# A change to a kernel

A Trainium2 kernel in Tile. Each change is traced through the code before it is run; then its result is given, and at the end why.

## The inputs

From the reference program:

~~~python
D_MODEL = 1024
BATCH = 1
SEQ = 256
DEPTH = 2
GRID_W = 64
CTX_LEN = 256
WIN_H = 8
WIN_W = 16
HD_A = 64
H_A = D_MODEL // 2 // HD_A
H_B = 4
DV_B = D_MODEL // 2 // H_B
DK_B = DV_B // 2
MLSTM_CHUNK = 64
HD_C = 128
H_C = D_MODEL // HD_C
KV_C = max(H_C // 4, 1)
Q_BLOCK = 128
ROPE_THETA = 10000.0
N_EXPERTS = 16
N_GROUPS = 4
EXP_PER_GROUP = N_EXPERTS // N_GROUPS
TOP_K = 2
D_FF_EXPERT = D_MODEL // 2
N_EVEN = (DEPTH + 1) // 2
N_ODD = DEPTH // 2
D_MIX = H_A * HD_A + H_B * DV_B
SIZES_EVEN = (H_A * HD_A, H_A * HD_A, H_A * HD_A,
              H_B * DK_B, H_B * DK_B, H_B * DV_B, H_B * DV_B, 4 * H_B)
D_IN_EVEN = sum(SIZES_EVEN)
SIZES_ODD = (H_C * HD_C, KV_C * HD_C, KV_C * HD_C)
D_IN_ODD = sum(SIZES_ODD)
EPS = 1e-6
NEG_BIG = -1e30
kernel_name = "hybrid_natten_mlstm_gqa_moe_prefix"
_drawn_inputs = setup_inputs
def setup_inputs(seed: int = 0) -> dict:
    key = jax.random.key(seed)
    ks = jax.random.split(key, 32)
    D = D_MODEL
    def nrm(k, shape, scale):
        return jax.random.normal(k, shape, jnp.float32) * scale
    i_b = nrm(ks[13], (N_EVEN, 2, H_B), 0.1)
    f_b = 3.0 + 3.0 * jax.random.uniform(ks[14], (N_EVEN, 2, H_B), jnp.float32)
    mlstm_gate_b = jnp.stack([i_b[:, 0], f_b[:, 0], i_b[:, 1], f_b[:, 1]], axis=1).reshape(N_EVEN, 4 * H_B)
    return {
        "x": nrm(ks[0], (BATCH, SEQ, D), 1.0),
        "c": nrm(ks[1], (BATCH, D), 1.0),
        "ctx": nrm(ks[2], (BATCH, CTX_LEN, D), 1.0),
        "c_ctx": nrm(ks[3], (D,), 1.0),
        "ada_w": nrm(ks[4], (DEPTH, D, 6 * D), 0.5 * D ** -0.5),
        "ada_b": nrm(ks[5], (DEPTH, 6 * D), 0.02),
        "norm_mix_g": 1.0 + nrm(ks[6], (DEPTH, D), 0.05),
        "norm_ffn_g": 1.0 + nrm(ks[7], (DEPTH, D), 0.05),
        "even_w_in": nrm(ks[8], (N_EVEN, D, D_IN_EVEN), D ** -0.5),
        "even_w_out": nrm(ks[9], (N_EVEN, D_MIX, D), D_MIX ** -0.5),
        "na_q_norm_g": 1.0 + nrm(ks[10], (N_EVEN, HD_A), 0.05),
        "na_k_norm_g": 1.0 + nrm(ks[11], (N_EVEN, HD_A), 0.05),
        "na_rpb": nrm(ks[12], (N_EVEN, H_A, 2 * WIN_H - 1, 2 * WIN_W - 1), 0.02),
        "mlstm_gate_b": mlstm_gate_b,
        "mlstm_norm_g": 1.0 + nrm(ks[15], (N_EVEN, H_B * DV_B), 0.05),
        "odd_w_in": nrm(ks[16], (N_ODD, D, D_IN_ODD), D ** -0.5),
        "odd_w_out": nrm(ks[17], (N_ODD, H_C * HD_C, D), (H_C * HD_C) ** -0.5),
        "gqa_q_norm_g": 1.0 + nrm(ks[18], (N_ODD, HD_C), 0.05),
        "gqa_k_norm_g": 1.0 + nrm(ks[19], (N_ODD, HD_C), 0.05),
        "router_w": nrm(ks[20], (D, N_EXPERTS), D ** -0.5),
        "router_b": nrm(ks[21], (N_EXPERTS,), 0.01),
        "exp_w1": nrm(ks[22], (DEPTH, N_EXPERTS, D, D_FF_EXPERT), D ** -0.5),
        "exp_w3": nrm(ks[23], (DEPTH, N_EXPERTS, D, D_FF_EXPERT), D ** -0.5),
        "exp_w2": nrm(ks[24], (DEPTH, N_EXPERTS, D_FF_EXPERT, D), D_FF_EXPERT ** -0.5),
    }
def setup_inputs(seed=0):
    import zlib
    import numpy as np
    out = dict(_drawn_inputs(seed))
    spreads = {}
    factors = {'na_q_norm_g': 8.0,
     'na_k_norm_g': 8.0,
     'na_rpb': 31.159,
     'mlstm_norm_g': 3.077,
     'gqa_q_norm_g': 8.0,
     'gqa_k_norm_g': 8.0}
    for name, (base, spread) in spreads.items():
        noise = np.random.default_rng([zlib.crc32(name.encode()), seed]).standard_normal(out[name].shape)
        drawn = base * np.exp(spread * noise) if base else spread * noise
        out[name] = __import__('jax').numpy.asarray(drawn.astype(out[name].dtype))
    for name, factor in factors.items():
        out[name] = (out[name] * factor).astype(out[name].dtype)
    return out
~~~

## The kernel

This version passes the check below. Parts that the changes do not touch are left out, as marked.

~~~python
import math
from contextlib import ExitStack
import concourse.bass as bass
import concourse.tile as tile
from concourse import mybir
F32 = mybir.dt.float32
F32R = mybir.dt.float32r
I32 = mybir.dt.int32
AF = mybir.ActivationFunctionType
OP = mybir.AluOpType
AX = mybir.AxisListType
PSUM = bass.MemoryType.PSUM
DRAM = bass.MemoryType.DRAM
P = 128
D = 1024
J = D // P
L = 256
S = 256
T = L + S
# ... lines 20 to 22 left out
H_C, HD_C, KV_C = 8, 128, 2
NE = 16
F = 512
EPS = 1e-6
NEG = -1e30
CAP, HALF = 128, 64
# ... lines 29 to 75 left out
def _model(tc, nc, ctx, A, out, dbg):
    V, SC, PE, GP, SY = nc.vector, nc.scalar, nc.tensor, nc.gpsimd, nc.sync
# ... lines 78 to 84 left out
    def wt_(shape, tag, dt=F32):
        pool = cur["late"] if tag in cur.get("lt", ()) else cur["wk"]
        return pool.tile(shape, dt, tag=tag, name=tag, bufs=cur["wb"].get(tag, 1))
# ... lines 88 to 103 left out
    def wtile(src, a, c, pool=None, t=None):
# ... lines 105 to 127 left out
    slots = const.tile([P, P], F32, name="slots")
    GP.iota(slots, pattern=[[1, P]], base=0, channel_multiplier=0, allow_small_or_imprecise_dtypes=True)
# ... lines 130 to 132 left out
    V.tensor_scalar(ident, jp, 0.0, None, op0=OP.is_equal)
# ... lines 134 to 139 left out
    V.tensor_scalar(home, pidx, float(T), None, op0=OP.add)
# ... lines 141 to 144 left out
    V.tensor_scalar(tri, jp, 0.0, None, op0=OP.is_gt)
    maskf = const.tile([P, P], F32, name="maskf")
    V.tensor_scalar(maskf, jp, 0.0, NEG, op0=OP.is_lt, op1=OP.mult)
    maskb = const.tile([P, P], F32, name="maskb")
    V.tensor_scalar(maskb, jp, 0.0, NEG, op0=OP.is_gt, op1=OP.mult)
# ... lines 150 to 157 left out
        V.tensor_scalar(x, src, mul, EPS, op0=OP.mult, op1=OP.add)
# ... lines 159 to 178 left out
    def square_sum(quads, j, tag, held=None):
# ... lines 180 to 195 left out
        n, nb = T, NB
# ... lines 197 to 205 left out
    def ada_tiles(l, g, pool=None):
        src = A["ada_w"][l].rearrange("(j p) c -> p j c", p=P)
        for k in range(J):
            yield wtile(src[:, k:k + 1, g * 2048:(g + 1) * 2048], 1, 2048, pool)
    def ada_group(l, g, tag="ad", tiles=None):
# ... lines 211 to 217 left out
        for v in range(2):
            src = pt.rearrange("p jj (v h r) -> p v h jj r", v=2, h=2)[:, v, :, :, 0:2]
            dst = mod[l][:, 2 * g + v].rearrange("p (h jj) m -> p h jj m", h=2)
# ... lines 221 to 227 left out
    def splitw(w, eng=V):
        a, b = w.shape[1:] if len(w.shape) == 3 else (1, w.shape[1])
        both = []
# ... lines 231 to 233 left out
        hi, lo = both
        SC.copy(hi, w)
        eng.tensor_tensor(lo, w, hi.bitcast(F32), op=OP.subtract)
# ... lines 237 to 242 left out
    def moe_shift(l, lat0, pool, tag, B2):
# ... lines 244 to 258 left out
        lp = pt_([P, nm * J * NE], tag)
        PE.matmul(lp, lhsT=ones, rhs=prod, start=True, stop=True)
        V.tensor_reduce(lgb, lp.rearrange("p (m j e) -> p m e j", m=nm, j=J), axis=AX.X, op=OP.add)
        yield brow, lgb
    def moe_front(l, lat0, A2, pool):
        n0 = lat0 * L
        n, nm = T - n0, 2 - lat0
        nb = n // P
# ... lines 267 to 270 left out
        def step(j):
# ... lines 272 to 291 left out
        def finish(rt, put_row, brow, lgb, counts=None):
# ... lines 293 to 297 left out
            rs = rt.tile([P, nb], F32, name="rs")
            rsqrt(rs, tp[:, :, 0], 1.0 / D, [P, nb])
# ... lines 300 to 306 left out
            R = lambda name, k=NE: rt.tile([P, nb, k], F32, name=name)
            g4 = [P, nb, 4, 4]
            v4 = lambda t: t.rearrange("p b (g e) -> p b g e", g=4)
            score, sel, t0, t1 = R("score"), R("sel"), R("t0"), R("t1")
            for b in range(nb):
                V.scalar_tensor_tensor(t1[:, b, :], tp[:, b, 32:32 + NE], rs[:, b:b + 1], lgb[:, b * P // L, :],
# ... lines 313 to 317 left out
            V.tensor_tensor(sel, score, rb[:, None, :].to_broadcast([P, nb, NE]), op=OP.add)
            rank, gs, grank = R("rank"), R("gs", 4), R("grank", 4)
            msk, pos, wts = R("msk"), R("pos"), R("wts")
            def ranks(dst, src, x, name):
                d = rt.tile([P, x, 4, 4], F32, name="d" + name)
                s4 = [P, x, 4, 4]
                V.tensor_tensor(d, src[:, :, None, :].to_broadcast(s4), src[:, :, :, None].to_broadcast(s4), op=OP.subtract)
                V.tensor_tensor(d, d, below[:, None].to_broadcast(s4), op=OP.is_gt)
                V.tensor_reduce(dst, d, axis=AX.X, op=OP.add)
            m4 = lambda t: t.rearrange("p b (g e) -> p (b g) e", g=4)
            ranks(m4(rank), m4(sel), 4 * nb, "e")
            V.scalar_tensor_tensor(t0, rank, 2.0, sel, op0=OP.is_lt, op1=OP.mult)
            V.tensor_reduce(gs, v4(t0), axis=AX.X, op=OP.add)
# ... lines 331 to 333 left out
            V.scalar_tensor_tensor(v4(msk), v4(rank), 2.0, grank[:, :, :, None].to_broadcast(g4), op0=OP.is_lt, op1=OP.mult)
            mx = R("mx", 1)
            pp = pt_([P, nb, NE], "t")
            for c in range(nb - 1):
                PE.matmul(pp[:, c + 1:, :], lhsT=ones, rhs=msk[:, c:c + 1, :].to_broadcast([P, nb - 1 - c, NE]),
# ... lines 339 to 342 left out
            V.tensor_scalar(t0, msk, -1e6, 1e6, op0=OP.mult, op1=OP.add)
            V.tensor_tensor(t1, score, msk, op=OP.mult)
            V.tensor_reduce(mx, t1, axis=AX.X, op=OP.add)
            V.reciprocal(mx, mx)
            V.tensor_tensor(pos, pp, t0, op=OP.add)
            V.tensor_tensor(wts, t1, mx.to_broadcast([P, nb, NE]), op=OP.mult)
            rows_half(1)
            return pos, wts, msk
        return step, finish
# ... lines 352 to 361 stand in the diff
        V.tensor_tensor(perm, rank[:, None, :].to_broadcast(sq_), slots[:, 0:DYN, None].to_broadcast(sq_), op=OP.is_equal)
        V.tensor_tensor(ahead, perm, slots[:, None, FIX:NE].to_broadcast(sq_), op=OP.mult)
        V.tensor_reduce(byrank, ahead, axis=AX.X, op=OP.add)
# ... lines 365 to 379 stand in the diff
        V.tensor_reduce(lst[:, 0, :], le, axis=AX.X, op=OP.add)
        V.tensor_tensor(le, le, ext[:, None, :].to_broadcast(sq_), op=OP.mult)
        V.tensor_reduce(lst[:, 1, :], le, axis=AX.X, op=OP.add)
        V.tensor_tensor(lst[:, 2, :], slots[:, 0:NX], lst[:, 1, :], op=OP.subtract)
        V.tensor_tensor(le, slots[:, None, 0:NE].to_broadcast(sq_), lst[:, 0, :, None].to_broadcast(sq_), op=OP.is_equal)
        V.tensor_tensor(le, le, cap[:, None, :].to_broadcast(sq_), op=OP.mult)
# ... lines 386 to 393 stand in the diff
                A["exp_w2"][l].rearrange("e (p j) d -> e p j d", p=P))
    below = const.tile([P, 4, 4], F32, name="below")
    V.tensor_tensor(below, slots[:, None, 0:4].to_broadcast([P, 4, 4]), slots[:, 0:4, None].to_broadcast([P, 4, 4]), op=OP.is_lt)
    V.tensor_scalar(below, below, -1.2e-38, None, op0=OP.mult)
    BIG = 6
    BLOCKS = [(0,), (1,), (8, 9), (2,), (3,), (10, 11), (4,), (5,), (12, 13), (6,), (7,), (14, 15)]
    class Stream:
        def __init__(self):
            self.w, self.ctl, self.reg, self.loaded = experts(0), None, {}, {}
            up = lambda i: [(l, x, q) for x in range(2) for q in range(2) for l in BLOCKS[i]]
            down = lambda i: [(l, 2, q) for q in range(2) for l in BLOCKS[i]]
            self.todo = [k for i in range(FIX) for k in up(i)] + [k for i in range(FIX) for k in down(i)]
            for i in range(FIX, len(BLOCKS) + 1):
                self.todo += (up(i) if i < len(BLOCKS) else []) + (down(i - 1) if i > FIX else [])
        def load(self):
            l, x, q = self.todo.pop(0)
            w = self.w[x]
            if l < FIX:
                src = w[l]
            else:
                if l not in self.reg:
                    c = NX + 1 + l
                    self.reg[l] = nc.values_load(self.ctl[0:1, c:c + 1], engines=[mybir.EngineType.SP], min_val=0, max_val=NE - 1)
                src = w[bass.ds(self.reg[l], 1)].rearrange("o p j f -> p (o j) f")
            m = 4 if x < 2 else 2
            self.loaded[l, x, q] = wtile(src[:, m * q:m * q + m, :], m, 2048 // m)
        def take(self, *key):
            while key not in self.loaded:
                self.load()
            return self.loaded[key]
    def moe_rows(finish, shift, rows, yacc, fst, st, rt, ahead1, stream):
        yr = None
        n, nb = T, NB
        w1, w3, w2 = experts(0)
        halves = {}
        def put_row(b, i, tp, r, shift):
            if i == 0:
                halves[b] = wt_([P, D], "xg")
# ... lines 432 to 438 left out
        cn = pt_([P, NE], "pj")
        def counts(msk):
            for b in range(nb):
                PE.matmul(cn, lhsT=ones, rhs=msk[:, b, :], start=(b == 0), stop=(b == nb - 1))
        pos, wts, msk = finish(rt, put_row, *shift, counts)
# ... lines 444 to 451 left out
        aux = rt.tile([P, nb, NE, 4], F32R, name="aux")
        lpos, lwts = rt.tile([P, nb, NE], F32, name="lpos"), rt.tile([P, nb, NE], F32, name="lwts")
        GP.memset(aux[:, :, :, 3].bitcast(F32), 0.0)
        def put_aux(aux, pos, wts):
            m = pos.shape[-1]
            SC.copy(aux[:, :, :, 1], wts)
            V.tensor_tensor(aux[:, :, :, 2], wts, aux[:, :, :, 1].bitcast(F32), op=OP.subtract)
            V.tensor_tensor(aux[:, :, :, 0], pcol[:, :, None].to_broadcast([P, nb, m]), pos, op=OP.subtract)
        put_aux(aux[:, :, 0:FIX], pos[:, :, 0:FIX], wts[:, :, 0:FIX])
# ... lines 461 to 478 left out
        ahead, source = [], parts()
        def part():
            while len(ahead) <= LOOK and None not in ahead:
                ahead.append(next(source, None))
            return ahead.pop(0)
        def one_hot(i):
            ls = BLOCKS[i]
            m = len(ls)
            src = (pos if i < FIX else lpos)[:, :, ls[0]:ls[0] + m, None]
            oh = wt_([P, nb, P], "oh", F32R)
            V.tensor_tensor(oh.rearrange("p b (l r) -> p b l r", l=m), slots[:, None, None, 0:P // m].to_broadcast([P, nb, m, P // m]),
                            src.to_broadcast([P, nb, m, P // m]), op=OP.is_equal)
            return oh
        def slot_rows(oh, auxcol, idx, we, m=1):
            tb = pt_([P, 4 * m], "ad")
            for b in range(nb):
                PE.matmul(tb, lhsT=oh[:, b], rhs=auxcol(b), start=(b == 0), stop=(b == nb - 1))
            for i in range(m):
                s = slice(P // m * i, P // m * (i + 1))
                V.tensor_scalar(idx[s], tb[s, 4 * i:4 * i + 1], home[s], None, op0=OP.add)
                V.tensor_reduce(we[s], tb[s, 4 * i + 1:4 * i + 3], axis=AX.X, op=OP.add)
            return tb
        def way_back(ohs, back):
            bp = pt_([P, T], "pj")
            for b in range(nb):
                PE.transpose(bp[:, b * P:(b + 1) * P], ohs[:, b].bitcast(F32), ident)
            SC.copy(back, bp)
        def gather(idx, tag="xg"):
            xg = wt_([P, D], tag)
            GP.indirect_dma_start(out=xg, out_offset=None, in_=rows[:, :],
                                  in_offset=bass.IndirectOffsetOnAxis(ap=idx[:, :1], axis=0))
            return xg
        def scatter(ys, idx):
            GP.indirect_dma_start(out=yacc[:, :], out_offset=bass.IndirectOffsetOnAxis(ap=idx[:, :1], axis=0),
                                  in_=ys, in_offset=None, compute_op=OP.add)
        def table(i):
            l, m = BLOCKS[i][0], len(BLOCKS[i])
            IDX[i], WE[i] = wt_([P, 1], "idx", I32), wt_([P, 1], "we")
            oh = one_hot(i)
            tb = slot_rows(oh, lambda b: aux[:, b, l:l + m, :], IDX[i], WE[i], m)
            if m == 2:
                IDX2[i] = wt_([HALF, 1], "idx2", I32)
                V.tensor_tensor(IDX2[i], tb[HALF:, 4:5], home[HALF:], op=OP.add)
            if i:
                XG[i] = gather(IDX[i])
# ... lines 524 to 531 left out
        def x_turn(i):
            if is_small(i):
                XH[i] = wt_([P, J, P], "xh")
            else:
                XH[i], XL[i] = wt_([P, J, P], "xh", F32R), wt_([P, J, P], "xl", F32R)
# ... lines 537 to 541 left out
        def x_first(oh):
            XH[0], XL[0] = wt_([P, J, P], "xh", F32R), wt_([P, J, P], "xl", F32R)
            for h in range(2):
                xt = pt_([P, 4, P], "a")
                for j in range(4):
                    for b in range(nb):
                        PE.matmul(xt[:, j, :], lhsT=halves[b][:, (4 * h + j) * P:(4 * h + j + 1) * P], rhs=oh[:, b].bitcast(F32),
                                  start=(b == 0), stop=(b == nb - 1))
                if h == 0:
                    SC.activation(nothing, xt[:, 0, 0:1], AF.Silu)
                done = x_split(0, h, xt)
            return done
        def two_halves(out, lhsT, rhs, start, stop):
            with_last = PE.matmul(out[HALF:], lhsT=lhsT[:, HALF:], rhs=rhs[1], start=start, stop=stop)
            with tc.issue_after(with_last.ins):
                PE.matmul(out[0:HALF], lhsT=lhsT[:, 0:HALF], rhs=rhs[0], start=start, stop=stop)
        def up(i):
            H13[i] = []
            for x in range(2):
                h_ = pt_([P, F], "o")
# ... lines 562 to 570 left out
                for kk in range(4):
                    hi, lo = part()
                    for k in (2 * kk, 2 * kk + 1):
                        PE.matmul(h_, lhsT=XH[i][:, k, :], rhs=hi[:, k % 2, :], start=(k == 0), stop=False)
                        PE.matmul(h_, lhsT=XH[i][:, k, :], rhs=lo[:, k % 2, :], start=False, stop=False)
                        PE.matmul(h_, lhsT=XL[i][:, k, :], rhs=hi[:, k % 2, :], start=False, stop=(k == J - 1))
        def silu_product(ac, h1, h3):
            chunks = lambda t: t.rearrange("p (q k) -> p k q", k=4)
            a = ac.rearrange("p (k q) -> p k q", k=4)
            SC.activation(a, chunks(h1), AF.Silu)
            V.tensor_tensor(a, a, chunks(h3), op=OP.mult)
        def gated(i):
            AC[i] = wt_([P, F], "ac")
# ... lines 584 to 596 left out
        def down_(i):
# ... lines 598 to 600 left out
            for k in range(4):
                if is_small(i):
                    ws = [stream.take(l, 2, k // 2)[:, k % 2, :] for l in BLOCKS[i]]
                else:
                    hi, lo = part()
                for c in range(2):
# ... lines 607 to 610 left out
                    PE.matmul(yp[c], lhsT=AH[i][:, k, :], rhs=hi[:, s], start=(k == 0), stop=False)
                    PE.matmul(yp[c], lhsT=AH[i][:, k, :], rhs=lo[:, s], start=False, stop=False)
                    PE.matmul(yp[c], lhsT=AL[i][:, k, :], rhs=hi[:, s], start=False, stop=(k == 3))
                yield
            if i in DIR:
                Y[i] = wt_([P, D], "ys" if i < DIR[-1] else "xh", F32R), wt_([P, D], "xg", F32R)
# ... lines 617 to 620 left out
            elif is_small(i):
                ys = [wt_([P, D], "ys")[0:HALF] for _ in range(2)]
                for c in range(2):
                    s = slice(c * 512, (c + 1) * 512)
                    SC.activation(ys[0][:, s], yp[c][0:HALF], AF.Copy, scale=WE[i][0:HALF])
                    V.tensor_tensor(ys[1][:, s], yp[c][HALF:], WE[i][HALF:, 0:1].to_broadcast([HALF, 512]), op=OP.mult)
                scatter(ys[0], IDX[i][0:HALF])
                scatter(ys[1], IDX2[i])
            else:
                ys = wt_([P, D], "ys")
                for c in range(2):
                    SC.activation(ys[:, c * 512:(c + 1) * 512], yp[c], AF.Copy, scale=WE[i])
                scatter(ys, IDX[i])
            yield
        def residual0(j, ps):
            for m in range(2):
                s = slice(m * L, (m + 1) * L)
                V.scalar_tensor_tensor(XT[:, j, s], ps[:, s], mod[0][:, 5, j, m:m + 1], XT[:, j, s], op0=OP.mult, op1=OP.add)
        oh0 = table(0)
# ... lines 640 to 666 stand in the diff
            V.tensor_copy(px, pos[:, :, bass.ds(e, 1)].rearrange("p b o -> p (b o)"))
            V.tensor_scalar(px, px, off, None, op0=OP.subtract)
            wx = fb.tile([P, nb], F32, name="wx0")
            V.tensor_copy(wx, wts[:, :, bass.ds(e, 1)].rearrange("p b o -> p (b o)"))
            axx = fb.tile([P, nb, 1, 4], F32R, name="axx")
            V.memset(axx.bitcast(F32), 0.0)
            put_aux(axx, px[:, :, None], wx[:, :, None])
            idx, we = fb.tile([P, 1], I32, name="idxf"), fb.tile([P, 1], F32, name="wef")
            ohs = wt_([P, nb, P], "oh", F32R)
            V.tensor_tensor(ohs, slots[:, None, :].to_broadcast([P, nb, P]), px[:, :, None].to_broadcast([P, nb, P]), op=OP.is_equal)
            slot_rows(ohs, lambda b: axx[:, b, 0, :], idx, we)
# ... lines 678 to 684 stand in the diff
                    PE.transpose(xt[:, j, :], xg[:, (4 * i + j) * P:(4 * i + j + 1) * P], ident)
                V.tensor_copy(xs[:, 4 * i:4 * i + 4], xt)
            hh = []
            for wsrc in (w1, w3):
                src = wsrc[bass.ds(e, 1)].rearrange("o p j f -> p (o j) f")
# ... lines 690 to 696 stand in the diff
                        PE.matmul(h_, lhsT=xs[:, k, :], rhs=w[:, i, :], start=(k == 0), stop=(k == J - 1))
            ac = wt_([P, F], "ac")
            silu_product(ac, *hh)
            at = pt_([P, 4, P], "pj")
            for k in range(4):
                PE.transpose(at[:, k, :], ac[:, k * P:(k + 1) * P], ident)
            as_ = wt_([P, 4, P], "ah")
            V.tensor_copy(as_, at)
# ... lines 705 to 711 stand in the diff
                              start=(k == 0), stop=(k == 3))
            ys = wt_([P, D], "ys")
            SC.activation(ys[:, 0:512], yp[0], AF.Copy, scale=we)
            V.tensor_scalar(ys[:, 512:], yp[1], we, None, op0=OP.mult)
            for j in range(J):
                o = pt_([P, T], "a")
# ... lines 718 to 725 stand in the diff
            V.tensor_scalar(second, second.bitcast(F32), float(-HALF), None, op0=OP.add)
            for _ in range(PRE, LOOK + 1):
                ahead.append(next(source))
            for i in range(2, LEAD):
                table(i)
        n_ = len(BLOCKS)
        for i in range(n_ + 1):
            if i < n_:
# ... lines 734 to 736 left out
            if i == n_ - 1:
                backs = wt_([P, 2, T], "xg", F32R)
# ... lines 739 to 772 left out
        quads, held = pt_([P, T], "ad"), {}
        tags = ("a", "a", "o", "o", "pj", "t", "t", "a")
        for j0, j1 in ((0, 6), (6, 8)):
# ... lines 776 to 780 left out
            for j in range(j0, j1):
                sums(j)
                residual0(j, acc[j])
                square_sum(quads, j, "hi", held)
        return quads
    def moe_chip(finish, shift, fst, rt, rowp):
        n, nb = S, S // P
        w1, w3, w2 = experts(1)
        r_hi = rowp.tile([P, nb, D], F32R, name="r_hi")
        r_lo = rowp.tile([P, nb, D], F32R, name="r_lo")
        def put_row(b, i, tp, r, shift):
            t = wt_([P, F], "ac").rearrange("p (k q) -> p k q", k=J)
            hi, lo = halves_of(r_hi[:, b], i), halves_of(r_lo[:, b], i)
            V.scalar_tensor_tensor(t, tp, r, shift, op0=OP.mult, op1=OP.add)
            SC.copy(hi, t)
            GP.tensor_tensor(lo, t, hi.bitcast(F32), op=OP.subtract)
        cn = pt_([P, NE], "ad")
        def counts(msk):
            for b in range(nb):
                PE.matmul(cn, lhsT=ones, rhs=msk[:, b, :], start=(b == 0), stop=(b == nb - 1))
        pos, wts, msk = finish(rt, put_row, *shift, counts)
        fst.close()
        fb = fst.enter_context(tc.tile_pool(name="fb1", bufs=1, reuse_waits="tile"))
# ... lines 804 to 807 left out
        for t in acc:
            PE.matmul(t, lhsT=zero, rhs=zero[:, None, :].to_broadcast([P, 4, P]), start=True, stop=False, skip_group_check=True)
        QUART = HALF // 2
        MED = 5
        LAST = FIX + 1 + MED
        SMALL0 = LAST + 1
        LANES = SMALL0 + DYN - 1 - MED
        GROUPS = [(0, 1), (9, 10), (2, 3), (11, 12), (4, 5), (13, 14), (6, 7), (15, 16), (LAST,)]
        OH, X = {}, {}
        def pick(src, *parts):
            total = sum(len(ps) * width for ps, width in parts)
            ohs = wt_([P, nb, 4 * HALF], "oh", F32R)[:, :, 0:total]
            x = wt_([P, J, 4 * HALF], "x")[:, :, 0:total]
# ... lines 821 to 851 left out
        def up_small(h, xs, load):
            for half in range(2):
                ws = [[load(), load()] for _ in xs]
                for i in range(4):
                    k = 4 * half + i
                    side_by_side((h, 2 * c + e, xs[e][:, k, :], ws[e][c][:, i, :], k == 0, k == J - 1)
                                 for e in range(2) for c in range(2))
        def gated(h):
            ac = wt_([P, F], "ac")
            chunks = lambda t: t.rearrange("p (q k) -> p k q", k=4)
            a = ac[64:128].rearrange("p (k q) -> p k q", k=4)
            SC.activation(a, chunks(h[0:64]), AF.Silu)
            V.tensor_tensor(a, a, chunks(h[64:128]), op=OP.mult)
            return ac
        def a_turn(ac):
            at = pt_([P, 4, HALF], "ad")
            for k in range(4):
                PE.transpose(at[:, k, :], ac[64:128, k * P:(k + 1) * P], ident[64:128, 64:128])
            a = wt_([P, 4, HALF], "at")
# ... lines 871 to 874 left out
        def down_pair(both, load, shared):
            y = [pt_([P, 512], "o") for _ in range(2)]
            ws = {(q, i): load() for q in range(2) for i in range(2 - shared)}
            for q, c in [(q, c) for c in range(2) for q in range(2)]:
                ws.setdefault((q, 1), ws[q, 0])
                for k in (2 * q, 2 * q + 1):
                    for i, a in enumerate(both):
# ... lines 882 to 901 left out
        def weighted(ys, we):
            yh, yl = (wt_([P, D], t, F32R) for t in ("yh", "yl"))
            for c, y in enumerate(ys):
# ... lines 905 to 917 left out
        def pass_tiles():
            ex = {}
            def of(w, p):
                return w[p] if p < FIX else w[bass.ds(ex[p], 1)].rearrange("o p j f -> p (o j) f")
            for es in GROUPS:
                es = [e for e in es if e != FIX + 1]
                for e in es:
                    if e >= FIX:
                        c = nx + 1 + e
                        ex[e] = nc.values_load(ctl[0:1, c:c + 1], engines=[mybir.EngineType.SP], min_val=0, max_val=NE - 1)
                small = es[0] >= SMALL0
                for e, q in [(e, q) for q in range(2) for e in es] if small else [(e, q) for e in es for q in range(2)]:
                    for w in (w1, w3):
                        yield of(w, e)[:, 4 * q:4 * q + 4, :], 4, F
                for q in range(2):
                    for e in es:
                        yield (of(w2, e)[:, 2 * q:2 * q + 2, :], 2, D) if e != LAST else (of(w2, e)[:, :, q * 512:(q + 1) * 512], 4, 512)
        tiles, early = pass_tiles(), []
        load = lambda: early.pop(0) if early else wtile(*next(tiles))
        srcs = [next(tiles) for _ in range(12)]
        early.extend(wtile(*src) if i not in (XS, YT) else None for i, src in enumerate(srcs))
        if XS < 12:
            early[XS] = wtile(*srcs[XS], t=wt_([P, 2048], "x"))
        if YT < 12:
            early[YT] = [wtile(srcs[YT][0][:, i:i + 1], 1, D, t=wt_([P, D], t)) for i, t in enumerate(("yh", "yl"))]
        R = lambda name, *k: rt.tile([P, *k], F32, name=name)
# ... lines 944 to 950 stand in the diff
        pt = y[:, 0:nb * DYN * DYN].rearrange("p (b r e) -> p b r e", b=nb, r=DYN)
        V.memset(pw, FAR)
        for t, src in enumerate((pos, wts)):
            for b in range(nb):
                V.tensor_tensor(pt[:, b], perm, src[:, b, None, FIX:].to_broadcast(sq_), op=OP.mult)
            V.tensor_reduce(pr[:, t], pt, axis=AX.X, op=OP.add)
            V.tensor_copy(pw[:, t, :, 0:FIX], src[:, :, 0:FIX])
        for l, r, m in RANKS:
            V.tensor_copy(pw[:, :, :, l:l + m].rearrange("p t b l -> p (t b) l"), pr[:, :, :, r:r + m].rearrange("p t b l -> p (t b) l"))
        V.tensor_copy(pw[:, 1, :, FIX + 1], pw[:, 1, :, FIX])
        V.tensor_scalar(pw[:, 0, :, FIX + 1], pw[:, 0, :, FIX], float(HALF), None, op0=OP.subtract)
        V.tensor_scalar(pw[:, 0], pw[:, 0], 1e3, None, op0=OP.min)
        first = pick(pos, (range(FIX), HALF))
        for _ in first:
            pass
        pp = pt_([32, S], "ad")
        for b in range(nb):
            PE.transpose(pp[:, b * P:(b + 1) * P], pw[:, 0, b, :], ident)
        SC.copy(posT[0:32], pp)
        cap, big = R("cap", NE), R("big", DYN)
        V.memset(cap, float(HALF))
# ... lines 972 to 978 stand in the diff
            wp = pt_([P, S + 1], "ad")
            w = QUART if small else HALF
            for c in range(P // w):
                e = es[c % m]
                oh, i = OH[e]
                for b in range(nb):
                    PE.matmul(wp[w * c:w * c + w, S:], lhsT=oh[:, b, i].bitcast(F32), rhs=pw[:, 1, b, e:e + 1],
                              start=(b == 0), stop=(b == nb - 1))
            row = wt_([P, P], "row", F32R)
            r = P // w // m
            V.tensor_copy(row.rearrange("p (r m w) -> p r m w", r=r, m=m),
                          ident[:, None, es[0]:es[0] + m, None].to_broadcast([P, r, m, w]))
# ... lines 991 to 999 left out
        def later():
            at_ = pw[:, 0]
            yield from pick(at_, (range(9, 13), QUART), (range(2, 4), HALF))
            yield from pick(at_, (range(4, 6), HALF), (range(13, 17), QUART))
            yield from pick(at_, (range(6, SMALL0), HALF))
        dst = out.rearrange("(j p) t -> p j t", p=P)
        def residual1(j, ps):
            V.scalar_tensor_tensor(XT[:, j, L:], ps, mod[1][:, 5, j, 1:2], XT[:, j, L:], op0=OP.mult, op1=OP.add)
# ... lines 1008 to 1014 stand in the diff
                V.tensor_copy(px, pos[:, :, bass.ds(e, 1)])
                V.tensor_scalar(px, px, off, None, op0=OP.subtract)
                wx = fb.tile([P, nb, 1], F32, name="wx")
                V.tensor_copy(wx, wts[:, :, bass.ds(e, 1)])
                oh = fb.tile([P, nb, HALF], F32R, name="ohf")
                x = wt_([P, J, HALF], "y")
                V.tensor_tensor(oh, slots[:, None, 0:HALF].to_broadcast([P, nb, HALF]), px.to_broadcast([P, nb, HALF]), op=OP.is_equal)
                for _ in picked(oh, x, HALF):
# ... lines 1023 to 1028 left out
                spread(wp, lambda b: px[:, b, :].to_broadcast([P, P]), nb)
                we = fb.tile([P, 1], F32, name="wef")
# ... lines 1031 to 1034 left out
                s1, s3, s2 = (w[bass.ds(e, 1)].rearrange("o p j f -> p (o j) f") for w in (w1, w3, w2))
                ex = [w[bass.ds(e, 1)].rearrange("o p j f -> p (o j) f") for w in (w1, w3, w2)]
                srcs = [(w[:, 4 * q:4 * q + 4, :], 4, F) for q in range(2) for w in ex[0:2]]
                srcs += [(ex[2][:, 2 * q:2 * q + 2, :], 2, D) for q in range(2)]
                load = lambda: wtile(*srcs.pop(0))
                h = pt_([P, F], "o")
                up([h], [x], load)
                y = down_one(a_turn(gated(h)), load)
                ys = wt_([P, F], "ac")
                SC.activation(ys, y, AF.Copy, scale=we)
                for j in range(J):
                    o = pt_([P, S], "a")
                    PE.matmul(o, lhsT=ys[:, j % 4 * P:(j % 4 + 1) * P], rhs=back[:, j // 4, :], start=True, stop=True)
                    residual1(j, o)
                SY.dma_start(dst, XT[:, :, L:])
        AHEAD = [(2, 2), (1, 1), (1, 1), (0, 0), (2, 2)] + [(0, 0)] * 4
        picks, prev = later(), None
        for es in GROUPS:
            shared, small = FIX in es, es[0] >= SMALL0
            acs = []
            if shared:
                hs = [pt_([P, F], "o") for _ in es]
                up(hs, [X[e] for e in es], load)
                acs = [gated(h) for h in hs]
                put_back(*prev, False)
            else:
                for e in es[0:1] if small else es:
                    h = pt_([P, F], "o")
                    if small:
                        up_small(h, [X[e] for e in es], load)
                    else:
                        up([h], [X[e]], load)
# ... lines 1067 to 1074 left out
            if len(es) == 2:
                if not small:
                    ats.append(a_turn(acs[1]))
                ys = [down_small(ats[0], load)] if small else down_pair(ats, load, shared)
                for _ in range(after):
                    next(picks)
                prev = (*weighted(ys, we), backs)
        yh, yl = (wt_([P, F], t, F32R) for t in ("yh", "yl"))
# ... lines 1083 to 1091 left out
        for j0 in (0, 4):
# ... lines 1093 to 1096 left out
            for j in range(j0, j0 + 4):
                residual1(j, acc[j // 2][:, j % 2, :])
                if j % 2:
                    SY.dma_start(dst[:, j - 1:j + 1, :], XT[:, j - 1:j + 1, L:])
        further()
    m0 = ExitStack()
    zp = m0.enter_context(tc.tile_pool(name="zp", bufs=1, reuse_waits="tile"))
# ... lines 1104 to 1108 left out
    cur.update(wk=wk, wb={"hi": 2, "lo": 2, "y": 3, "p": 3, "mx": 4, "sm": 4, "rd": 4, "rn": 2})
# ... lines 1110 to 1141 left out
        V.tensor_tensor(h_lo[j], y, h_hi[j].bitcast(F32), op=OP.subtract)
    xst.close()
    at = ExitStack()
# ... lines 1145 to 1149 left out
    def mm3(ps, hi, lo, xhi, xlo, first, last, flip=False):
        f = (lambda a, b, **k: PE.matmul(ps, lhsT=b, rhs=a, **k)) if flip else (lambda a, b, **k: PE.matmul(ps, lhsT=a, rhs=b, **k))
        f(hi, xhi, start=first, stop=False)
        f(lo, xhi, start=False, stop=False)
        f(hi, xlo, start=False, stop=last)
    first = [pt_([P, T], t) for t in ("pj", "o")]
    for k in range(J):
        for ps, (hi, lo) in zip(first, parts):
            mm3(ps, hi[:, k, :], lo[:, k, :], h_hi[k], h_lo[k], k == 0, k == J - 1)
    def proj_fm(w, m, tag="pj"):
        hi, lo = splitw(w[:, :, m * P:(m + 1) * P])
# ... lines 1161 to 1164 left out
    def proj_tm(c0, put):
        ps = [pt_([P, 512], t) for t in ("pj", "o", "a", "o")]
        for kk in range(4):
# ... lines 1168 to 1170 left out
            hi, lo = splitw(w[:, i0:i0 + 2, :])
# ... lines 1172 to 1220 left out
    def attention(pr):
        nb_ = ap.tile([P, 2, 6, 64], F32, tag="nab", name="nab", bufs=2)
        SY.dma_start(nb_, A["nabias"][:, 2 * pr:2 * pr + 2])
        for lat in range(2):
# ... lines 1225 to 1254 left out
            if not lat:
                both = zp.tile([P, 2, T], F32R, tag="qz", name="oa", bufs=5)
# ... lines 1257 to 1266 left out
    def gates():
# ... lines 1268 to 1272 left out
        for r in range(2):
            src = wg.rearrange("p j (r fi x) -> p j r fi x", r=2, fi=2)[:, :, r]
            hi, lo = (t.rearrange("p j (fi r x) -> p j r fi x", fi=2, r=2)[:, :, r, :, 0:4] for t in (ghi, glo))
# ... lines 1276 to 1280 left out
        V.tensor_scalar(gz, ps, gbias, None, op0=OP.add)
# ... lines 1282 to 1286 left out
        V.tensor_scalar(b_, a_, 1.0, None, op0=OP.add)
        V.tensor_scalar(c_, b_, -1.0, None, op0=OP.add)
        V.tensor_tensor(c_, a_, c_, op=OP.subtract)
        SC.activation(a_, b_, AF.Ln)
        V.reciprocal(b_, b_)
        V.tensor_tensor(c_, c_, b_, op=OP.mult)
        V.tensor_tensor(a_, a_, c_, op=OP.add)
# ... lines 1294 to 1303 left out
        V.tensor_tensor_scan(fc, one, lf, 0.0, op0=OP.mult, op1=OP.add)
# ... lines 1305 to 1338 left out
        V.tensor_scalar(jp, ones, dep, 0.0, op0=OP.mult, op1=OP.mult)
# ... lines 1340 to 1397 left out
    def mlstm_tail(h):
# ... lines 1399 to 1401 left out
        num, rds = [], []
# ... lines 1403 to 1431 left out
        V.tensor_tensor(t, tp, mo[h], op=OP.mult)
# ... lines 1433 to 1435 left out
        V.tensor_tensor(om_lo[h], t, om_hi[h].bitcast(F32), op=OP.subtract)
# ... lines 1437 to 1443 left out
    def out_part(xs, k0, nk, tags):
        for m in range(J):
# ... lines 1446 to 1448 left out
            hi, lo = splitw(w[:, :, m * P - c0:m * P - c0 + P])
# ... lines 1450 to 1475 left out
    frp = fst.enter_context(tc.tile_pool(name="fr0", bufs=1, side="right", reuse_waits="tile"))
    stream0 = Stream()
    A2, B2 = affine(0, 3, "ffn")
    step, finish = moe_front(0, 0, A2, frp)
# ... lines 1480 to 1491 left out
    rt = st.enter_context(tc.tile_pool(name="rt0", bufs=1, reuse_waits="tile"))
    wk = st.enter_context(tc.tile_pool(name="ew0", bufs=2, reuse_waits="tile"))
# ... lines 1494 to 1546 left out
        V.tensor_scalar(dst, ps, g, None, op0=OP.mult)
# ... lines 1548 to 1557 left out
        V.tensor_tensor(d, d, t, op=OP.add)
    def heads(todo, tags, other=iter(())):
# ... lines 1560 to 1569 left out
        for i, h in enumerate(todo):
            q = h < H_C
            dst, t0 = (q1[h], L) if q else (k1[:, h - H_C, :], 0)
# ... lines 1573 to 1588 left out
    def values():
        w = first_w[1280]
        ps = [pt_([P, 256], t) for t in ("pj", "o", "ad", "o")]
        for half in range(2):
            hi, lo = splitw(w[:, 4 * half:4 * half + 4, :])
# ... lines 1594 to 1625 left out
    def out_half1(k0):
        for c in range(2):
            w = wtile(w_out1[:, k0:k0 + 4, c * 512:(c + 1) * 512], 4, 512)
            for m in range(4):
                hi, lo = splitw(w[:, :, m * P:(m + 1) * P])
# ... lines 1631 to 1669 left out
    frp = fst.enter_context(tc.tile_pool(name="fr1", bufs=1, side="right", reuse_waits="tile"))
    A2, B2 = affine(1, 3, "ffn")
    *_, shift = moe_shift(1, 1, frp, "pj", B2)
    step, finish = moe_front(1, 1, A2, frp)
# ... lines 1674 to 1679 left out
    rt = st.enter_context(tc.tile_pool(name="rt1", bufs=1, reuse_waits="tile"))
# ... lines 1681 to 1750 left out
~~~

## The check

Each version is built for the chip and then run in the instruction-level simulator with its race detector on. The run must end, and the outputs must be finite and agree with the reference within bounds. A version can fail by a data race, a semaphore race, a deadlock, NaN or inf, wrong values, a read of memory that it has not written, or a refusal by the build. The simulator fills memory that was never written with NaN and refuses most reads of bytes that still belong to an earlier tile. Tile gives a tile its slot at its first write; tiles of one tag take their slots in the order in which the code first writes them, while other ready work may be reordered; a deadlock over slots is found when the kernel is built.

## Change 1, to the kernel above

~~~diff
--- before.py
+++ after.py
@@ -352,10 +352,10 @@
     FIX = 2
     DYN = NE - FIX
     NX = 16
-    def ranked(cn, both, lanes, ctl):
+    def ranked(cn, scratch, space, lanes, ctl):
         sq_ = [P, DYN, DYN]
-        ahead, perm = (both[:, i * DYN * DYN:(i + 1) * DYN * DYN].rearrange("p (r e) -> p r e", r=DYN) for i in range(2))
-        key, rank, byrank = (both[:, (2 * DYN + i) * DYN:][:, 0:DYN] for i in range(3))
+        ahead, perm = (t[:, 0:DYN * DYN].rearrange("p (r e) -> p r e", r=DYN) for t in (scratch, space))
+        key, rank, byrank = (space[:, (DYN + i) * DYN:][:, 0:DYN] for i in range(3))
         V.scalar_tensor_tensor(key, cn[:, FIX:], float(NE), slots[:, 0:DYN], op0=OP.mult, op1=OP.subtract)
         V.tensor_tensor(ahead, key[:, None, :].to_broadcast(sq_), key[:, :, None].to_broadcast(sq_), op=OP.is_gt)
         V.tensor_reduce(rank, ahead, axis=AX.X, op=OP.add)
@@ -365,15 +365,17 @@
         for l, r, m in lanes:
             V.tensor_copy(ctl[:, NX + 1 + l:][:, 0:m], byrank[0:1, r:r + m])
         return rank, perm
-    def blocks_beyond(rt, cn, cap, step, n, y, ctl):
-        R = lambda name, *k: rt.tile([P, *k], F32, name=name)
-        over, ext, inc, lst = R("over", NE), R("ext", NE), R("inc", NE), R("lst", 3, NX)
+    def blocks_beyond(rt, cn, cap, step, n, ctl):
+        over, ext, inc = (rt.tile([P, NE], F32, name=name) for name in ("over", "ext", "inc"))
         V.tensor_tensor(over, cn, cap, op=OP.subtract)
         V.tensor_scalar(ext, over, 0.0, None, op0=OP.is_gt)
         for k in range(1, n // step):
             V.scalar_tensor_tensor(ext, over, float(k * step), ext, op0=OP.is_gt, op1=OP.add)
         V.tensor_tensor_scan(inc, ones[:, 0:NE], ext, 0.0, op0=OP.mult, op1=OP.add)
         V.tensor_copy(ctl[:, NX:NX + 1], inc[0:1, NE - 1:NE])
+        return ext, inc
+    def block_list(pool, ext, inc, cap, step, y):
+        lst, num = y[:, NX * NE:(NE + 3) * NX].rearrange("p (t x) -> p t x", t=3), pool.tile([1, NX], I32, name="num")
         le = y[:, 0:NX * NE].rearrange("p (x e) -> p x e", e=NE)
         sq_ = [P, NX, NE]
         V.tensor_tensor(le, inc[:, None, :].to_broadcast(sq_), slots[:, 0:NX, None].to_broadcast(sq_), op=OP.is_le)
@@ -386,8 +388,8 @@
         V.tensor_reduce(lst[:, 1, :], le, axis=AX.X, op=OP.add)
         V.scalar_tensor_tensor(lst[:, 2, :], lst[:, 2, :], float(step), lst[:, 1, :], op0=OP.mult, op1=OP.add)
         V.tensor_scalar(lst[:, 0, :], lst[:, 0, :], float(NE - 1), None, op0=OP.min)
-        V.tensor_copy(ctl[:, 0:NX], lst[0:1, 0, :])
-        return lst
+        V.tensor_copy(num, lst[0:1, 0, :])
+        return lst, num
     def experts(l):
         return (A["exp_w1"][l].rearrange("e (p j) f -> e p j f", p=P),
                 A["exp_w3"][l].rearrange("e (p j) f -> e p j f", p=P),
@@ -640,27 +642,22 @@
         nx = NX
         ctl = rt.tile([1, nx + 1 + NE], I32, name="ctl")
         stream.ctl = ctl
-        space = wt_([P, F], "ac")
-        rank, perm = ranked(cn, space, ((FIX, 0, DYN),), ctl)
+        space = rt.tile([P, (DYN + 3) * DYN], F32, name="space")
+        rank, perm = ranked(cn, wt_([P, F], "ac"), space, ((FIX, 0, DYN),), ctl)
         cap = rt.tile([P, NE], F32, name="cap")
         V.memset(cap, float(CAP))
         V.tensor_scalar(cap[:, FIX:], rank, BIG - 0.5, float(CAP - HALF), op0=OP.is_lt, op1=OP.mult)
         V.tensor_scalar(cap[:, FIX:], cap[:, FIX:], float(HALF), None, op0=OP.add)
-        y = wt_([P, T], "y")
-        lst = blocks_beyond(rt, cn, cap, CAP, n, y, ctl)
-        for dst, src in ((lpos, pos), (lwts, wts)):
-            for b in range(0, nb, 2):
-                t = y[:, 0:2 * DYN * DYN].rearrange("p (b r e) -> p b r e", b=2, r=DYN)
-                for i in range(2):
-                    V.tensor_tensor(t[:, i], perm, src[:, b + i, None, FIX:].to_broadcast([P, DYN, DYN]), op=OP.mult)
-                V.tensor_reduce(dst[:, b:b + 2, FIX:], t, axis=AX.X, op=OP.add)
+        ext, inc = blocks_beyond(rt, cn, cap, CAP, n, ctl)
+        turned0 = x_first(oh0)
         for _ in range(PRE):
             ahead.append(next(source))
         todo = nc.values_load(ctl[0:1, nx:nx + 1], min_val=0, max_val=nx)
         est = ExitStack()
         fb = est.enter_context(tc.tile_pool(name="fb0", bufs=1, reuse_waits="tile"))
         with tc.For_i(0, todo, 1) as it:
-            e = nc.values_load(ctl[0:1, bass.ds(it, 1)], min_val=0, max_val=NE - 1)
+            lst, num = block_list(fb, ext, inc, cap, CAP, wt_([P, T], "y"))
+            e = nc.values_load(num[0:1, bass.ds(it, 1)], min_val=0, max_val=NE - 1)
             off = fb.tile([P, 1], F32, name="off")
             V.tensor_copy(off, lst[:, 2, bass.ds(it, 1)])
             px = fb.tile([P, nb], F32, name="px")
@@ -678,7 +675,7 @@
             xg = gather(idx, "hi")
             back = wt_([P, T], "y")
             way_back(ohs, back)
-            xs = wt_([P, J, P], "xh")
+            xs = wt_([P, 1024], "hi").rearrange("p (j r) -> p j r", j=J)
             for i in range(2):
                 xt = pt_([P, 4, P], "a")
                 for j in range(4):
@@ -690,7 +687,7 @@
                 h_ = pt_([P, F], "o")
                 hh.append(h_)
                 for kk in range(4):
-                    w = wt_([P, 1024], ("xl", "ys")[kk % 2]).rearrange("p (a b) -> p a b", a=2)
+                    w = wt_([P, 1024], ("lo", "ys")[kk % 2]).rearrange("p (a b) -> p a b", a=2)
                     SY.dma_start(w, src[:, 2 * kk:2 * kk + 2, :])
                     for i in range(2):
                         k = 2 * kk + i
@@ -705,7 +702,7 @@
             src = w2[bass.ds(e, 1)].rearrange("o p j d -> p (o j) d")
             yp = [pt_([P, 512], "t") for _ in range(2)]
             for k in range(4):
-                w = wt_([P, D], ("xl", "ys")[k % 2])
+                w = wt_([P, D], ("lo", "ys")[k % 2])
                 SY.dma_start(w, src[:, k, :])
                 for c in range(2):
                     PE.matmul(yp[c], lhsT=as_[:, k, :], rhs=w[:, c * 512:(c + 1) * 512],
@@ -718,8 +715,14 @@
                 PE.matmul(o, lhsT=ys[:, j * P:(j + 1) * P], rhs=back, start=True, stop=True)
                 residual0(j, o)
         est.close()
-        turned0 = x_first(oh0)
         table(1)
+        y = wt_([P, T], "y")
+        for dst, src in ((lpos, pos), (lwts, wts)):
+            for b in range(0, nb, 2):
+                t = y[:, 0:2 * DYN * DYN].rearrange("p (b r e) -> p b r e", b=2, r=DYN)
+                for i in range(2):
+                    V.tensor_tensor(t[:, i], perm, src[:, b + i, None, FIX:].to_broadcast([P, DYN, DYN]), op=OP.mult)
+                V.tensor_reduce(dst[:, b:b + 2, FIX:], t, axis=AX.X, op=OP.add)
         with tc.issue_after(turned0.ins):
             put_aux(aux[:, :, FIX:], lpos[:, :, FIX:], lwts[:, :, FIX:])
             second = aux[:, :, FIX + BIG:, 0].rearrange("p b (i l) -> p b i l", l=2)[:, :, :, 1]
@@ -944,7 +947,8 @@
         nx = NX
         ctl = rt.tile([1, nx + 1 + LANES], I32, name="ctl")
         RANKS = ((FIX, 0, 1), (FIX + 2, 1, MED), (SMALL0, MED + 1, DYN - 1 - MED))
-        rank, perm = ranked(cn, wt_([P, F], "ac"), RANKS, ctl)
+        space = wt_([P, F], "ac")
+        rank, perm = ranked(cn, space[:, 256:], space, RANKS, ctl)
         sq_ = [P, DYN, DYN]
         pw, pr = R("pw", 2, nb, 32), R("pwr", 2, nb, DYN)
         y = wt_([P, T], "y")
@@ -972,7 +976,7 @@
         V.tensor_scalar(big, rank, float(MED), float(QUART), op0=OP.is_le, op1=OP.mult)
         V.tensor_scalar(cap[:, FIX:], rank, 0.0, float(HALF), op0=OP.is_equal, op1=OP.mult)
         V.scalar_tensor_tensor(cap[:, FIX:], big, float(QUART), cap[:, FIX:], op0=OP.add, op1=OP.add)
-        lst = blocks_beyond(rt, cn, cap, HALF, n, y, ctl)
+        ext, inc = blocks_beyond(rt, cn, cap, HALF, n, ctl)
         def way(es):
             m = len(es)
             small = es[0] >= SMALL0
@@ -1008,7 +1012,8 @@
         def further():
             todo = nc.values_load(ctl[0:1, nx:nx + 1], min_val=0, max_val=nx)
             with tc.For_i(0, todo, 1) as it:
-                e = nc.values_load(ctl[0:1, bass.ds(it, 1)], min_val=0, max_val=NE - 1)
+                lst, num = block_list(fb, ext, inc, cap, HALF, wt_([P, T], "y"))
+                e = nc.values_load(num[0:1, bass.ds(it, 1)], min_val=0, max_val=NE - 1)
                 off = fb.tile([P, 1], F32, name="off")
                 V.tensor_copy(off, lst[:, 2, bass.ds(it, 1)])
                 px = fb.tile([P, nb, 1], F32, name="px")
~~~

### Trace

1. The hunks in order.
- H1 `ranked`: `ahead` comes from `scratch`; `perm`, `key`, `rank`, `byrank` come from `space`.
- H2 `blocks_beyond`: loses `lst` and `y`, returns `ext, inc`; new `block_list` places `lst` in `y` and takes a tile `num`.
- H3: expert ids go to `num`, not `ctl[:, 0:NX]`.
- H4 layer 0: `space` moves to pool `rt`; `x_first(oh0)` (tags "xh", "xl", PSUM "a") moves ahead of the `For_i`; the `lpos`/`lwts` loop leaves; `block_list` runs in the loop on tag "y", pool `fb`.
- H5: `xs` from tag "xh" to "hi".
- H6, H7: weight tiles from "xl" to "lo".
- H8: `lpos`/`lwts` loop after `table(1)`, on a new "y" tile.
- H9 to H11 layer 1: `scratch = space[:, 256:]`; `blocks_beyond` call; `block_list` inside `further`.

2. Offsets in `ranked`, DYN = 14. `perm` is `space[0:196]`. `key`, `rank`, `byrank` start at (14+i)*14 = 196, 210, 224 and end at 238. Layer 0's `space` has (14+3)*14 = 238 columns, an exact fit, and `scratch` is a 512-column "ac" tile. In layer 1 `ahead` is columns 256 to 452 of 512, clear of 0 to 238. No overlap, no overrun.

3. Offsets in `block_list`. `le` is `y[0:256]`; `lst` is `y[256:(16+3)*16 = 304]`, 48 columns = 3 x 16, inside T = 512. Are all rows written before reading? `lst[:, 0]` and `lst[:, 1]` come from reduces of `le`, `lst[:, 2]` from the subtract, all on VectorE in order. `ext`, `inc`, `cap` live in `rt` and are written before the loop. The work is the same on every trip. `num` gets all 16 columns before `values_load(num[0:1, ds(it, 1)])`, with `it` below `todo` <= 16. `ctl[:, 0:NX]` is now unwritten; its printed reads are column `nx` and columns `NX + 1 + l`, both still written.

4. Tag "y" in the layer 0 loop. The `block_list` tile is last read by `V.tensor_copy(off, lst[:, 2, ...])` and the copy into `num`. `back = wt_([P, T], "y")` is first written later by `SC.copy(back, bp)`, which depends on `ohs`, hence on `off`. With one slot the first tile can be released in time. The old `y` was finished before the loop, so no "y" tile is held across it as far as printed.

5. Can `xg` and `xs` share tag "hi"? `xg = gather(idx, "hi")`, then `xs` on "hi". For i = 0: four transposes read `xg` columns 0 to 511, then `V.tensor_copy(xs[:, 0:4], xt)` is the first write of `xs`. For i = 1: four transposes read `xg` columns 512 to 1023 into a second "a" tile. These stand ahead of the matmuls on `xs` in TensorE's order and do not read `xs`.
- With two "hi" slots both tiles live together and nothing blocks.
- With one "hi" slot, `xs` waits for the release of `xg`, which needs the i = 1 transposes, which need a second "a" slot while the first `xt` is unread. With two "a" slots this resolves; with one it is a cycle.
The printed `tags = ("a", "a", "o", "o", "pj", "t", "t", "a")` for j 0 to 5 suggests two live "a" accumulators, though their allocation is left out. On that reading the cycle opens in either case. The layer 0 MoE `wb` table is in left-out lines; the only printed table gives `"hi": 2, "lo": 2` for an earlier phase.

6. Are "hi" and "lo" free inside the loop? `for _ in range(PRE): ahead.append(next(source))` runs before the loop, and `part()` returns `hi, lo` pairs that are first consumed in `up`, after the loop. If those pairs carry tags "hi" and "lo", PRE slots of each are held across the loop. The old loop took one "hi" tile (`xg`), so PRE leaves at least one "hi" slot. The new loop needs either two, or one with the hand-over of step 5, which two "a" banks allow. For "lo": kk = 0 takes "lo", kk = 1 "ys", kk = 2 "lo", kk = 3 "ys". Each tile is released by its own two matmuls, which need `xs`, `h_` and that tile only, so one free slot is enough. `splitw` makes `hi` and `lo` in pairs in `both`, and the rest of the look-ahead, `range(PRE, LOOK + 1)`, is deferred until after the loop. That points to spare slots on both tags. `parts`, PRE, LOOK and the slot counts are left out, so this is not closed in numbers.

7. Slot sizes. `xg` on "hi" is already [P, 1024] fp32, 4096 bytes a partition; `xs` is the same, so "hi" does not grow. The "lo" weight tiles are also 4096 bytes; a `part()` has `hi[:, k % 2, :]` of 2 x 512 columns, 4096 bytes again. `rt` gains 952 bytes for `space` and loses 192 for `lst`; `fb` gains one `num` tile. The total cannot be formed from the printed lines; the growth is about 1 KiB.

8. `x_first` before the loop. `XH[0]`, `XL[0]` now live across the loop. The loop's uses of "xh" and "xl" are all moved off: `xs` and both weight lines. The loop's remaining `wt_` tags are "oh", "hi", "y", "lo", "ys", "ac", "ah". Both PSUM "a" tiles of `x_first` are read by `x_split` before the loop. `oh0` and `halves` (tag "xg") are now released earlier than before, which lowers pressure. `oh0` and `halves` are written by `table(0)` and `finish`, both earlier.

9. `tc.issue_after(turned0.ins)` now names an instruction before the loop. The edge points backwards in program order, so it adds no cycle among the dependencies themselves. The Trainium skill does not say how such an edge across a loop is treated.

10. The moved `lpos`/`lwts` loop. `perm` must outlast the loop: it lies in `rt`'s `space`, not in the "ac" slot that the loop reuses for `ac`. `t` spans 2 x 196 = 392 of 512 columns; b = 0, 2 cover nb = 4. Does anything read `lpos` earlier? The `For_i` body reads `pos` and `wts`. `table(1)` has 1 < FIX, so `one_hot` reads `pos`, and `aux[:, b, 1:2]` was written by the `GP.memset` (column 3) and the first `put_aux`. The first reads, `put_aux(aux[:, :, FIX:], ...)` and `table(2)`, follow the writes.

11. Layer 1. `rank` and `perm` stay in one "ac" tile, as before. In `further`, the `block_list` "y" tile is finished at `off` and `num`; `x = wt_([P, J, HALF], "y")` is written after `px`, which depends on `off`. `fb` is "fb1", open already and used by the same loop. The old `lst` in `rt` has no other printed reader.

12. Weighing. No fault is certain on the printed lines. Offsets, first writes and values are unchanged in meaning. The riskiest new accesses are `xs` on "hi" beside `xg` and the weights on "lo" while look-ahead parts may be held; the worst case would be a slot deadlock at build. The first is closed by the i = 1 transposes into a second `pt_([P, 4, P], "a")`, which free `xg` without needing `xs`. The second rests on the deferred `range(PRE, LOOK + 1)` and on counts left out. The version is expected to pass.

Verdict before the run: it passes the check (chance of passing: 70 in 100).

### Result

The version deadlocked.

~~~text
DeadlockException: Deadlock detected!
Tile lo_3495 (needed by I-3408, BassTileLoopBlock from kernel.py::658) is waiting for a slot of tag 'lo' (without tag= or offset=, a tile's tag is its name) of pool 'ew0' (bufs=4); only 2 of that tag's slots are held (by lo_3384, lo_3388), but this control-flow block can't start until as many are free as its body uses.
If the tiles on a line above must be live at the same time, raise bufs= for their tag or give some of them another tag.
  line 1752, in kernel: with _tile.TileContext(nc) as tc:
~~~

## Trying a fix

The message says the layer 0 `tc.For_i` block, I-3408, cannot start: tag "lo" of pool 'ew0' has bufs=4, lo_3384 and lo_3388 hold two, and lo_3495 belongs to its body. The held pair is likely the look-ahead from `range(PRE)`, consumed only after the loop. H6 and H7 put six weight tiles a trip on "lo": kk = 0 and 2 for w1 and w3, k = 0 and 2 for w2. Step 6 counted one free slot as enough, but the block wants as many as its body uses, more than the two left. The body must stay within two. One "lo" tile per trip, refilled after its matmuls, does that without raising `bufs`. H5 similarly raised "hi" from one tile to two, with an unprinted count; moving `xs` to the second free "lo" slot restores "hi" demand and leaves `XH[0]` and `XL[0]` alone.

~~~diff
--- before.py
+++ after.py
@@ -676,5 +676,6 @@
             back = wt_([P, T], "y")
             way_back(ohs, back)
-            xs = wt_([P, 1024], "hi").rearrange("p (j r) -> p j r", j=J)
+            xs = wt_([P, 1024], "lo").rearrange("p (j r) -> p j r", j=J)
+            wl = wt_([P, 1024], "lo")
             for i in range(2):
                 xt = pt_([P, 4, P], "a")
@@ -688,5 +689,5 @@
                 hh.append(h_)
                 for kk in range(4):
-                    w = wt_([P, 1024], ("lo", "ys")[kk % 2]).rearrange("p (a b) -> p a b", a=2)
+                    w = (wt_([P, 1024], "ys") if kk % 2 else wl).rearrange("p (a b) -> p a b", a=2)
                     SY.dma_start(w, src[:, 2 * kk:2 * kk + 2, :])
                     for i in range(2):
@@ -703,5 +704,5 @@
             yp = [pt_([P, 512], "t") for _ in range(2)]
             for k in range(4):
-                w = wt_([P, D], ("lo", "ys")[k % 2])
+                w = wt_([P, D], "ys") if k % 2 else wl
                 SY.dma_start(w, src[:, k, :])
                 for c in range(2):
~~~

The body now makes two "lo" tiles, `xs` and `wl`, against four slots with two held, and one "hi" tile as in the passing kernel. Each refill of `wl` waits for the matmuls that read its previous contents, so values stay the same. No slot grows. The remaining risk is a second shortage the first hid, such as "y", which now has two tiles in the body, the SBUF total, or something after the loop. Passing is likelier than not. Chance of passing: 80 in 100.

The patched version passed the check.

The run confirms that the build accepts the loop with `xs` and `wl` on "lo", and that the outputs hold in the simulator; the patched version was not run on a chip. That the held pair are the `range(PRE)` parts rests on left-out lines. The patch cures the fault for the check. It gives up separate tiles for the even weight loads: each refill waits for the matmuls that read `wl`. Moving `xs` off "hi" was not tested alone, so its need is unproven.

## Why change 1 failed

The deciding rule comes from the message: a control-flow block "can't start until as many are free as its body uses". Slots that are passed on inside the body do not lower that demand to one, and tiles whose readers have to follow the loop cannot give theirs back before it.

The earlier kernel had the same look-ahead, but its loop weights used "xl" and "ys". `XL[0]` of `x_first` was written after the loop, so it was not held across it. The calls of `x_turn`, which makes the other "xl" tiles in `moe_rows`, are left out.

On a chip. The build stops while the instructions are being ordered, so no program exists and nothing reaches a chip.

The trace in hindsight. Step 6 reached the place and left the counts open, but it reasoned from a false rule: "Each tile is released by its own two matmuls ... so one free slot is enough." It assumed that slots pass from tile to tile inside a `For_i` as in unrolled code, with no demand at entry. It listed kk = 0 to 3 once, two "lo" tiles, and left out that `for wsrc in (w1, w3)` repeats them and that the `w2` loop adds more.

Step 12 rested the pass on the deferred `range(PRE, LOOK + 1)`, which suggests only that some slots are spare. The patched version bears this out: two "lo" tiles in the body fit.

The "one with the hand-over of step 5" that step 6 allows for "hi" leans on the same assumption, since it counts on one free slot beside look-ahead parts that may be held. Steps 4 and 11 are not refuted: they pass on a "y" slot, and no printed "y" tile is held across the loop of step 4. Step 12 repeats it with "The first is closed by the i = 1 transposes". The message names neither "y" nor "hi". The patched version keeps two "y" tiles in the layer 0 body and passes, but it has one "hi" tile there, so no run shows by a pass that two would fit.

To carry over. When a change moves tiles inside a `tc.For_i` body onto another tag, count every tile of that tag in the body and check whether a tile of it is written before the loop and read after it. The loop needs its slots free at entry, so where such a tile holds one of them, hand-over within the body does not close the question.
